# A change to a kernel

A Trainium2 kernel in Tile. Each change is traced through the code before it is run; then its result is given, and at the end why.

## The inputs

From the reference program:

~~~python
D_MODEL = 1024
BATCH = 1
SEQ = 1024
DEPTH = 1
SSD_EXPAND = 2
SSD_D_INNER = SSD_EXPAND * D_MODEL
SSD_HEAD_DIM = 64
SSD_N_HEADS = SSD_D_INNER // SSD_HEAD_DIM
SSD_N_GROUPS = 4
SSD_HEADS_PER_GROUP = SSD_N_HEADS // SSD_N_GROUPS
SSD_D_STATE = 128
SSD_CONV_WIDTH = 4
SSD_CHUNK = 128
SSD_CONV_DIM = SSD_D_INNER + 2 * SSD_N_GROUPS * SSD_D_STATE
DT_MIN = 1e-3
DT_MAX = 1e-1
SC_WIDTH = D_MODEL
SC_CONV_WIDTH = 3
N_BRANCHES = 2
D_FF = 2816
FFN_CONV_WIDTH = 3
EPS = 1e-6
IN_SPLIT_SIZES = (SSD_D_INNER, SSD_CONV_DIM, SSD_N_HEADS,
                  SC_WIDTH, SC_WIDTH, SC_WIDTH, N_BRANCHES * D_MODEL)
D_IN_PROJ = sum(IN_SPLIT_SIZES)
kernel_name = "hybrid_ssd_shortconv_adaln_block"
_drawn_inputs = setup_inputs
def setup_inputs(seed: int = 0) -> dict:
    key = jax.random.key(seed)
    ks = jax.random.split(key, 32)
    f32 = jnp.float32
    def dense(k, fan_in, fan_out, scale=1.0):
        return jax.random.normal(k, (DEPTH, fan_in, fan_out), f32) * (scale * fan_in ** -0.5)
    def gain(k, n):
        return 1.0 + 0.05 * jax.random.normal(k, (DEPTH, n), f32)
    def small(k, shape, s=0.02):
        return s * jax.random.normal(k, shape, f32)
    u = jax.random.uniform(ks[8], (DEPTH, SSD_N_HEADS), f32)
    dt0 = jnp.exp(u * (np.log(DT_MAX) - np.log(DT_MIN)) + np.log(DT_MIN))
    dt_bias = dt0 + jnp.log(-jnp.expm1(-dt0))
    a_log = jnp.log(jax.random.uniform(ks[9], (DEPTH, SSD_N_HEADS), f32, 1.0, 16.0))
    return {
        "x": jax.random.normal(ks[0], (BATCH, SEQ, D_MODEL), f32),
        "c": jax.random.normal(ks[1], (BATCH, D_MODEL), f32),
        "ada_w": dense(ks[2], D_MODEL, 6 * D_MODEL, 0.5),
        "ada_b": small(ks[3], (DEPTH, 6 * D_MODEL)),
        "mix_pre_g": gain(ks[4], D_MODEL),
        "mix_post_g": gain(ks[5], D_MODEL),
        "w_in": dense(ks[6], D_MODEL, D_IN_PROJ),
        "ssd_conv_w": jax.random.normal(ks[7], (DEPTH, SSD_CONV_WIDTH, SSD_CONV_DIM), f32) * SSD_CONV_WIDTH ** -0.5,
        "ssd_conv_b": small(ks[10], (DEPTH, SSD_CONV_DIM)),
        "ssd_dt_bias": dt_bias,
        "ssd_a_log": a_log,
        "ssd_d": 1.0 + 0.1 * jax.random.normal(ks[11], (DEPTH, SSD_N_HEADS), f32),
        "ssd_norm_g": gain(ks[12], SSD_D_INNER),
        "w_ssd_out": dense(ks[13], SSD_D_INNER, D_MODEL),
        "sc_conv_w": jax.random.normal(ks[14], (DEPTH, SC_CONV_WIDTH, SC_WIDTH), f32) * SC_CONV_WIDTH ** -0.5,
        "w_sc_out": dense(ks[15], SC_WIDTH, D_MODEL),
        "w_o": dense(ks[16], D_MODEL, D_MODEL),
        "ffn_pre_g": gain(ks[17], D_MODEL),
        "ffn_post_g": gain(ks[18], D_MODEL),
        "w_up": dense(ks[19], D_MODEL, 2 * D_FF),
        "ffn_conv_w": jax.random.normal(ks[20], (DEPTH, FFN_CONV_WIDTH, 2 * D_FF), f32) * FFN_CONV_WIDTH ** -0.5,
        "ffn_conv_b": small(ks[21], (DEPTH, 2 * D_FF)),
        "w_down": dense(ks[22], D_FF, D_MODEL),
    }
def setup_inputs(seed=0):
    import zlib
    import numpy as np
    out = dict(_drawn_inputs(seed))
    spreads = {}
    factors = {'mix_post_g': 3.4,
     'ssd_conv_b': 8.0,
     'ssd_d': 4.643,
     'ssd_norm_g': 6.223,
     'ffn_pre_g': 2.99,
     'ffn_post_g': 3.975,
     'ffn_conv_b': 7.261}
    for name, (base, spread) in spreads.items():
        noise = np.random.default_rng([zlib.crc32(name.encode()), seed]).standard_normal(out[name].shape)
        drawn = base * np.exp(spread * noise) if base else spread * noise
        out[name] = __import__('jax').numpy.asarray(drawn.astype(out[name].dtype))
    for name, factor in factors.items():
        out[name] = (out[name] * factor).astype(out[name].dtype)
    return out
~~~

## The kernel

This version passes the check below. Parts that the changes do not touch are left out, as marked.

~~~python
from contextlib import ExitStack
import concourse.bass as bass
import concourse.tile as tile
from concourse import mybir
from concourse.masks import make_identity
from concourse._compat import with_exitstack
F32 = mybir.dt.float32
F32R = mybir.dt.float32r
BF16 = mybir.dt.bfloat16
AF = mybir.ActivationFunctionType
ALU = mybir.AluOpType
P = 128
T = 1024
D = 1024
KT = D // P
NG = 4
# ... lines 17 to 25 left out
]
@with_exitstack
def hybrid_kernel(ctx: ExitStack, tc: tile.TileContext, x, pack, ada_w, w_in,
                  w_ssd, w_sc, w_o, w_up, w_down, out):
    nc = tc.nc
    V, S, G, PE, SY = nc.vector, nc.scalar, nc.gpsimd, nc.tensor, nc.sync
    const = ctx.enter_context(tc.tile_pool(name="const", bufs=1))
    rawp = ctx.enter_context(tc.tile_pool(name="rawp", bufs=4))
    ev = ctx.enter_context(tc.tile_pool(name="ev", bufs=4))
    qp = ctx.enter_context(tc.tile_pool(name="qp", bufs=10))
    act = ctx.enter_context(tc.tile_pool(name="act", bufs=36))
    small = ctx.enter_context(tc.tile_pool(name="small", bufs=4))
    dram = ctx.enter_context(tc.tile_pool(name="dram", bufs=1, space=bass.MemoryType.DRAM))
    class Scope:
        def __init__(self):
            self.es = ExitStack()
        def pool(self, name, bufs, **kw):
            return self.es.enter_context(tc.tile_pool(name=name, bufs=bufs, **kw))
        def psum(self, name, bufs):
            return self.pool(name, bufs, space=bass.MemoryType.PSUM)
        def close(self):
            self.es.close()
    cur = {}
    def evt(name):
        return ev.tile([P, T], F32, tag="ev", name=name)
    def qt(name):
        return qp.tile([P, 512], F32, tag="q", name=name)
    def bank(name):
        return cur["sp"].tile([P, 512], F32, tag="sp", name=name)
    npack = sum(n for _, n in PACK)
    pk = const.tile([P, npack], F32, name="pk")
    SY.dma_start(pk, pack)
    cv = {}
    off = 0
    for nm, n in PACK:
        cv[nm] = pk[:, off:off + n]
        off += n
    ident = const.tile([P, P], F32, name="ident")
    make_identity(nc, ident)
    ones = const.tile([P, P], F32, name="ones")
    G.memset(ones, 1.0)
    nhalf = const.tile([P, 1], F32, name="nhalf")
    G.memset(nhalf, -0.5)
    xbc_d = [dram.tile([P, 6, T], F32, name=f"xbc_d{g}") for g in range(NG)]
    z_d = [dram.tile([P, 4, T], F32, name=f"z_d{g}") for g in range(NG)]
    y_d = [dram.tile([P, 4, T], F32, name=f"y_d{g}") for g in range(NG)]
    ysc_d = [dram.tile([P, T], F32, name=f"ysc_d{i}") for i in range(KT)]
    gate_d = [dram.tile([P, T], F32, name=f"gate_d{i}") for i in range(16)]
# ... lines 74 to 79 stand in the diff
        m = small.tile([P, 1], F32, tag="ms", name=name + "_m")
        V.tensor_scalar(m, ss, 1.0 / n, EPS, op0=ALU.mult, op1=ALU.add)
        r = small.tile([P, 1], F32, tag="rstd", name=name)
        G.tensor_tensor(r, m, nhalf, op=ALU.pow)
        return r
    def load_raw(src, name):
        raw = rawp.tile([P, T], F32, tag="raw", name=name + "_raw")
        SY.dma_start(raw, src)
        return raw
    def split(src, hi, lo):
        S.copy(hi, src)
        V.tensor_sub(lo, src, hi.bitcast(F32))
    def load_split(src, name):
        raw = load_raw(src, name)
        hi = cur["wp"].tile([P, T], F32R, tag="hi", name=name + "_hi")
        lo = cur["wp"].tile([P, T], F32R, tag="lo", name=name + "_lo")
        split(raw, hi, lo)
        return [(hi[:, k * P:(k + 1) * P], lo[:, k * P:(k + 1) * P]) for k in range(8)]
    def small_split(src, name):
        hi = cur["ws"].tile([P, 512], F32R, tag="whi", name=name + "_hi")
        lo = cur["ws"].tile([P, 512], F32R, tag="wlo", name=name + "_lo")
        split(src, hi, lo)
        return [(hi[:, k * P:(k + 1) * P], lo[:, k * P:(k + 1) * P]) for k in range(4)]
    def gemm_into(ps, A, W):
        n = len(A)
        for k in range(n):
            wh, wl = W[k]
            for th in range(2):
                ah, al = A[k][th]
                PE.matmul(ps[th], wh, ah, start=(k == 0), stop=False)
                PE.matmul(ps[th], wh, al, start=False, stop=False)
            for th in range(2):
                PE.matmul(ps[th], wl, A[k][th][0], start=False, stop=(k == n - 1))
    def gemm(A, W, name):
        ps = cur["pm"].tile([P, 2, 512], F32, tag="mm", name=name)
        gemm_into([ps[:, 0, :], ps[:, 1, :]], A, W)
        return ps.rearrange("p a b -> p (a b)")
    def product(ps, A, W, first):
        for k in range(4):
            wh, wl = W[k]
            ah, al = A[k]
            skip = not first
            PE.matmul(ps, wh, ah, start=(first and k == 0), stop=False, skip_group_check=skip)
            PE.matmul(ps, wh, al, start=False, stop=False, skip_group_check=skip)
            PE.matmul(ps, wl, ah, start=False, stop=(k == 3), skip_group_check=skip)
    def pair(A, src0, src1, name):
        r0 = load_raw(src0, name + "_0")
        r1 = load_raw(src1, name + "_1")
        b11, b21, b12, b22 = r0[:, 0:512], r0[:, 512:T], r1[:, 0:512], r1[:, 512:T]
        w11 = small_split(b11, name + "_b11")
        w21 = small_split(b21, name + "_b21")
        def tt(n):
            return cur["ws"].tile([P, 512], F32, tag="t", name=f"{name}_{n}", bufs=3)
        t1 = tt("t1")
        V.tensor_sub(t1, b12, b11)
        w1 = small_split(t1, name + "_t1")
        t2 = tt("t2")
        V.tensor_sub(t2, b22, t1)
        w2 = small_split(t2, name + "_t2")
        w22 = small_split(b22, name + "_b22")
        t3 = tt("t3")
        V.tensor_sub(t3, b22, b12)
        w3 = small_split(t3, name + "_t3")
        t4 = tt("t4")
        V.tensor_sub(t4, b21, t2)
        w4 = small_split(t4, name + "_t4")
        p1 = bank(name + "_p1")
        p2 = bank(name + "_p2")
        p5 = bank(name + "_p5")
        u0 = evt(name + "_u0")
        u1 = evt(name + "_u1")
        product(p1, A["11"], w11, True)
        q1 = qt(name + "_q1")
        S.copy(q1, p1)
        product(p2, A["12"], w21, True)
        V.tensor_tensor(u0[:, 0:512], p2, q1, op=ALU.add)
        product(p5, A["s1"], w1, True)
        q5 = qt(name + "_q5")
        S.copy(q5, p5)
        product(p1, A["s2"], w2, False)
        q6 = qt(name + "_q6")
        S.copy(q6, p1)
        product(p5, A["s4"], w22, False)
        V.tensor_tensor(u1[:, 0:512], p5, q6, op=ALU.add)
        product(p1, A["s3"], w3, False)
        V.tensor_tensor(u1[:, 512:T], p1, q5, op=ALU.add)
        product(p1, A["22"], w4, False)
        S.copy(u0[:, 512:T], p1)
        return u0, u1
    def new_act(name, pool=None):
        if pool is None:
            return act.tile([P, 512], F32R, tag="act", name=name)
        return pool.tile([P, 512], F32R, tag="sx", name=name)
    def split_act(src, name, pool=None):
        d = (new_act(name + "h", pool), new_act(name + "l", pool))
        split(src, *d)
        return d
# ... lines 177 to 192 stand in the diff
    def plus_one(r, g):
        V.scalar_tensor_tensor(r, r, 1.0, cv[g], op0=ALU.add, op1=ALU.mult)
        return r
    def ada_gate(i, g, dst, name):
        r = ada_chan(i, name)
        V.tensor_mul(r, r, cv[g])
        for hf in range(2):
            d = qt(f"{name}_d{hf}")
            for j in range(4):
                V.tensor_scalar(d[:, j * P:(j + 1) * P], ident, r[:, hf * 4 + j:hf * 4 + j + 1], None, op0=ALU.mult)
            ps = bank(f"{name}_ps{hf}")
            PE.matmul(ps, ones, d, start=True, stop=True)
            e = qt(f"{name}_e{hf}")
            S.copy(e, ps)
            SY.dma_start(dst[:, hf * 512:hf * 512 + 512], e)
    junk = const.tile([P, D], BF16, name="junk")
    def sumsq(src, name):
# ... lines 210 to 253 stand in the diff
    def load_x(th):
        xs = []
        for j in range(4):
            i = th * 4 + j
            xt = evt(f"x{i}")
            SY.dma_start(xt, x[i * P:(i + 1) * P, :])
            r = rstd_from(sumsq(xt, f"xss{i}"), D, f"xr{i}")
            V.tensor_scalar(xt, xt, r, None, op0=ALU.mult)
# ... lines 262 to 296 stand in the diff
            u = qt(f"dt_u{th}")
            V.tensor_scalar(u, e, 1.0, None, op0=ALU.add)
            l = qt(f"dt_l{th}")
            S.activation(l, u, AF.Ln)
            V.tensor_scalar(v, v, 0.0, None, op0=ALU.max)
            V.tensor_add(v, v, l)
            V.scalar_tensor_tensor(e, u, -1.0, e, op0=ALU.add, op1=ALU.subtract)
            V.reciprocal(u, u)
            V.tensor_mul(e, e, u)
            V.tensor_sub(v, v, e)
            a = qt(f"dt_a{th}")
            V.tensor_scalar(a, v, nega, None, op0=ALU.mult)
            cs = qt(f"dt_cs{th}")
            for c in range(4):
                sl = slice(c * P, (c + 1) * P)
                V.tensor_tensor_scan(cs[:, sl], ones, a[:, sl], 0.0, op0=ALU.mult, op1=ALU.add)
            SY.dma_start(acs_d[th * 4:th * 4 + 4].rearrange("c h l -> h c l"),
                         cs[0:32, :].rearrange("h (c l) -> h c l", c=4))
            st = qt(f"dt_st{th}")
            S.copy(st[0:32, :], cs[0:32, :])
            V.tensor_copy(st[32:64, :], v[32:64, :])
            S.activation(st[64:96, :], cs[64:96, :], AF.Exp)
            for c in range(4):
                sl = slice(c * P, (c + 1) * P)
                S.activation(st[96:128, sl], cs[96:128, sl], AF.Exp, scale=-1.0,
                             bias=cs[96:128, c * P + P - 1:c * P + P])
            ps = bank(f"tokps{th}")
# ... lines 324 to 330 stand in the diff
            u = us[o]
            t = g * 6 + j + o
            w = cv["ssd_w"][:, t * 4:t * 4 + 4]
            v = evt(f"xv{t}")
            S.activation(v, u, AF.Identity, scale=w[:, 3:4], bias=cv["ssd_b"][:, t:t + 1])
            for k in (2, 1, 0):
                s = 3 - k
                V.scalar_tensor_tensor(v[:, s:], u[:, :T - s], w[:, k:k + 1], v[:, s:], op0=ALU.mult, op1=ALU.add)
            S.activation(v, v, AF.Silu)
            SY.dma_start(xbc_d[g][:, j + o, :], v)
    def z_pair(g, j):
        us = pair(A1, w_in[1 + g * 10 + 6 + j], w_in[1 + g * 10 + 7 + j], f"z{g}_{j}")
        for o in range(2):
            S.activation(us[o], us[o], AF.Silu)
            SY.dma_start(z_d[g][:, j + o, :], us[o])
# ... lines 346 to 358 stand in the diff
        a21[k] = split_act(t, f"a21b_{k}")
    A1p = [(A1["11"][k], a21[k]) for k in range(4)] + [(A1["12"][k], A1["22"][k]) for k in range(4)]
    ph = Scope()
    ld = ph.pool("ld", 2)
    sw = ph.pool("sw", 1)
    mask = sw.tile([P, P], F32, name="mask")
    G.memset(mask, 1.0)
    G.affine_select(out=mask, in_=mask, pattern=[[1, P]], base=0, channel_multiplier=-1,
# ... lines 367 to 372 stand in the diff
        for c in range(NCH):
            nm = f"{g}_{c}"
            if c % 2 == 0:
                tsl = slice(c * P, c * P + 256)
                xb = ld.tile([P, 6, 256], F32, tag="xb", name=f"xb{nm}")
                SY.dma_start(xb, xbc_d[g][:, :, tsl])
                zt = ld.tile([P, 4, 256], F32, tag="zt", name=f"zt{nm}")
                SY.dma_start(zt, z_d[g][:, :, tsl])
                yo = ld.tile([P, 4, 256], F32, tag="yo", name=f"yo{nm}")
            cs = slice((c % 2) * P, (c % 2) * P + P)
            hs = slice(g * 8, g * 8 + 8)
            E = ld.tile([P, 8, P], F32, tag="E", name=f"E{nm}")
            SY.dma_start(E.rearrange("p h l -> p (h l)"),
                         acs_d[c, hs, :].rearrange("h l -> (h l)").partition_broadcast(P))
            if c < NCH - 1 and c > 0:
                cd = small.tile([P, 8], F32, tag="cd", name=f"cd{nm}")
                S.activation(cd, E[:, :, P - 1], AF.Exp)
            tS = tokS[:, c]
            ps = bank(f"xT{nm}")
            for i in range(4):
                PE.transpose(ps[:, i * P:(i + 1) * P], xb[:, i, cs], ident)
            xdt = sw.tile([P, 8, 64], F32, tag="xdt", name=f"xdt{nm}", bufs=2)
            V.tensor_tensor(xdt, ps.rearrange("p (h d) -> p h d", h=8), bc(tS[:, 1, hs], 64), op=ALU.mult)
            pb = bank(f"BT{nm}")
            PE.matmul(pb[:, P:2 * P], xb[:, 4, cs], xb[:, 5, cs], start=True, stop=True)
            sm = sw.tile([P, P], F32, tag="sm", name=f"sm{nm}")
            V.tensor_tensor(sm, pb[:, P:2 * P], mask, op=ALU.mult)
            if c < NCH - 1:
                PE.transpose(pb[:, 0:P], xb[:, 4, cs], ident)
                Bt = sw.tile([P, P], F32, tag="Bt", name=f"Bt{nm}")
                S.copy(Bt, pb[:, 0:P])
                xw = sw.tile([P, 8, 64], F32, tag="xw", name=f"xw{nm}")
                G.tensor_tensor(xw, xdt, bc(tS[:, 3, hs], 64), op=ALU.mult)
            for h in range(8):
                V.tensor_scalar(E[:, h, :], E[:, h, :], tS[:, 0, g * 8 + h:g * 8 + h + 1], 0.0,
                                op0=ALU.subtract, op1=ALU.min)
            S.activation(E, E, AF.Exp)
            V.tensor_tensor(E, E, sm.unsqueeze(1).to_broadcast([P, 8, P]), op=ALU.mult)
            pd = bank(f"yd{nm}")
            for h in range(8):
                PE.matmul(pd[:, h * 64:(h + 1) * 64], E[:, h, :], xdt[:, h, :], start=True, stop=True)
            y = sw.tile([P, 512], F32, tag="y", name=f"y{nm}", bufs=2)
            if c > 0:
                po = bank(f"yoff{nm}")
                PE.matmul(po, xb[:, 5, cs], state, start=True, stop=True)
                V.tensor_tensor(y.rearrange("p (h d) -> p h d", h=8), po.rearrange("p (h d) -> p h d", h=8),
                                bc(tS[:, 2, hs], 64), op=ALU.mult)
                V.tensor_tensor(y, pd, y, op=ALU.add)
            else:
                S.copy(y, pd)
            if c < NCH - 1:
                pst = bank(f"st{nm}")
                PE.matmul(pst, Bt, xw.rearrange("p h d -> p (h d)"), start=True, stop=True)
                ns = sw.tile([P, 512], F32, tag="state", name=f"state{nm}", bufs=2)
                if c > 0:
                    G.tensor_tensor(ns.rearrange("p (h d) -> p h d", h=8),
                                    state.rearrange("p (h d) -> p h d", h=8), bc(cd, 64), op=ALU.mult)
                    V.tensor_tensor(ns, pst, ns, op=ALU.add)
                else:
                    S.copy(ns, pst)
# ... lines 433 to 457 stand in the diff
        ct = evt(f"sct{i}")
        S.copy(ct, pc)
        W = load_split(w_in[41 + i * 3 + 1], f"wsh{i}")
        ph = gemm(A1p, W, f"sch{i}")
        V.tensor_tensor(ct, ph, ct, op=ALU.mult)
        w = cv["sc_w"][:, i * 3:i * 3 + 3]
        u = evt(f"scu{i}")
        S.activation(u, ct, AF.Copy, scale=w[:, 2:3])
        for k in (1, 0):
            s = 2 - k
            V.scalar_tensor_tensor(u[:, s:], ct[:, :T - s], w[:, k:k + 1], u[:, s:], op0=ALU.mult, op1=ALU.add)
        W = load_split(w_in[41 + i * 3 + 2], f"wsb{i}")
        pb = gemm(A1p, W, f"scb{i}")
        V.tensor_tensor(u, pb, u, op=ALU.mult)
        SY.dma_start(ysc_d[i], u)
    def gate_tile(i):
# ... lines 474 to 581 stand in the diff
        for j in range(2):
            t = j * KF + i
            w = cv["ffn_w"][:, t * 3:t * 3 + 3]
            v = evt(f"uv{i}_{j}")
            S.activation(v, us[j], AF.Identity, scale=w[:, 2:3], bias=cv["ffn_b"][:, t:t + 1])
            for k in (1, 0):
                s = 2 - k
                V.scalar_tensor_tensor(v[:, s:], us[j][:, :T - s], w[:, k:k + 1], v[:, s:], op0=ALU.mult, op1=ALU.add)
            if j == 0:
                S.activation(v, v, AF.Silu)
            vs.append(v)
        V.tensor_mul(vs[0], vs[0], vs[1])
        SY.dma_start(f_d[i], vs[0])
    ph.close()
    ph = Scope()
    wd = ph.pool("wd", 5)
    fa = ph.pool("fa", 14)
    gp = ph.pool("gp", 1)
    cur["sp"] = ph.psum("b8", 8)
    G2 = gp.tile([P, D], F32, name="G2")
    SY.dma_start(G2, g_d[1])
    LAST = 5
    def down_mm(pss, op, j, k):
        fh, fl, wh, wl = op
        js = slice(j * P, (j + 1) * P)
        for oh in range(2):
            os = slice(oh * 512, oh * 512 + 512)
            PE.matmul(pss[j][oh], fh[:, js], wh[:, os], start=(k == 0), stop=False)
            PE.matmul(pss[j][oh], fh[:, js], wl[:, os], start=False, stop=False)
        for oh in range(2):
            os = slice(oh * 512, oh * 512 + 512)
            PE.matmul(pss[j][oh], fl[:, js], wh[:, os], start=False, stop=(k == KF - 1))
    for th in range(2):
        pss = [[bank(f"dps{th}_{j}_{oh}") for oh in range(2)] for j in range(4)]
        ops = []
        for k in range(KF):
            raw = qt(f"fr{th}_{k}")
            SY.dma_start(raw, f_d[k][:, th * 512:th * 512 + 512])
            fh = new_act(f"fh{th}_{k}")
            if k % 2:
                fl = fa.tile([P, 512], F32R, tag="fa", name=f"fl{th}_{k}")
            else:
                fl = new_act(f"fl{th}_{k}")
            split(raw, fh, fl)
            wr = load_raw(w_down[k * P:(k + 1) * P, :], f"wd{th}_{k}")
            wh = wd.tile([P, T], F32R, tag="hi", name=f"wd_hi{th}_{k}")
            wl = wd.tile([P, T], F32R, tag="lo", name=f"wd_lo{th}_{k}")
# ... lines 629 to 633 left out
        for j in range(4):
# ... lines 635 to 637 left out
            xt = load_raw(x1_d[i], f"x1r{i}")
# ... lines 639 to 646 left out
def _layout(a):
# ... lines 648 to 663 left out
    def tiles(m, cs):
# ... lines 665 to 668 left out
    ws = g("w_ssd_out")[0]
    oc = [i * P for i in range(8)]
    w_ssd = np.concatenate([tiles(ws[:1024], oc), tiles(ws[1024:], oc)])
    w_sc = tiles(g("w_sc_out")[0], oc)
# ... lines 673 to 682 left out
    parts = {
# ... lines 684 to 696 left out
        "dt_bias": np.tile(g("ssd_dt_bias")[0], 4)[:, None],
# ... lines 698 to 705 left out
def kernel(**inputs):
# ... lines 707 to 710 left out
    for name, a in zip(_NAMES, _layout(inputs)):
        arrays[f"in_{name}_dram"] = a
        args.append(nc.dram_tensor(f"in_{name}_dram", a.shape, mybir.dt.from_np(a.dtype), kind="ExternalInput").ap())
    args.append(nc.dram_tensor("out_0_dram", (1, T, D), F32, kind="ExternalOutput").ap())
# ... lines 715 to 718 left out
~~~

## The check

Each version is built for the chip and then run in the instruction-level simulator with its race detector on. The run must end, and the outputs must be finite and agree with the reference within bounds. A version can fail by a data race, a semaphore race, a deadlock, NaN or inf, wrong values, a read of memory that it has not written, or a refusal by the build. The simulator fills memory that was never written with NaN and refuses most reads of bytes that still belong to an earlier tile. Tile gives a tile its slot at its first write; tiles of one tag take their slots in the order in which the code first writes them, while other ready work may be reordered; a deadlock over slots is found when the kernel is built.

## Change 1, to the kernel above

~~~diff
--- before.py
+++ after.py
@@ -74,6 +74,7 @@
     f_d = [dram.tile([P, T], F32, name=f"f_d{i}") for i in range(KF)]
     x1_d = [dram.tile([P, D], F32, name=f"x1_d{i}") for i in range(NCH)]
     g_d = [dram.tile([P, D], F32, name=f"g_d{i}") for i in range(2)]
+    h2_d = [dram.tile([P, 512], F32, name=f"h2_d{k}") for k in range(KT)]
     a21_d = [dram.tile([P, 512], F32, name=f"a21_d{k}") for k in range(4)]
     acs_d = dram.tile([NCH, 32, P], F32, name="acs_d")
     def rstd_from(ss, n, name):
@@ -177,16 +178,18 @@
     csil = const.tile([P, 8], F32, name="csil")
     S.activation(csil, cv["c"], AF.Silu)
     def ada_chan(i, name):
-        acc = evt(name)
+        acc = [qt(f"{name}_acc{h}") for h in range(2)]
         for k in range(KT):
             pc = load_raw(ada_w[k * P:(k + 1) * P, i * D:(i + 1) * D], f"{name}_p{k}")
-            if k == 0:
-                V.tensor_scalar(acc, pc, csil[:, 0:1], None, op0=ALU.mult)
-            else:
-                V.scalar_tensor_tensor(acc, pc, csil[:, k:k + 1], acc, op0=ALU.mult, op1=ALU.add)
-        ps = bank(name + "_ps")
+            for h in range(2):
+                src = pc[:, h * 512:h * 512 + 512]
+                if k == 0:
+                    V.tensor_scalar(acc[h], src, csil[:, 0:1], None, op0=ALU.mult)
+                else:
+                    V.scalar_tensor_tensor(acc[h], src, csil[:, k:k + 1], acc[h], op0=ALU.mult, op1=ALU.add)
+        ps = cur["ax"].tile([P, 512], F32, tag=cur["axt"], name=name + "_ps")
         for j in range(KT):
-            PE.matmul(ps[:, j:j + 1], acc[:, j * P:(j + 1) * P], ones[:, 0:1], start=True, stop=True)
+            PE.matmul(ps[:, j:j + 1], acc[j // 4][:, (j % 4) * P:(j % 4 + 1) * P], ones[:, 0:1], start=True, stop=True)
         r = const.tile([P, 8], F32, name=name + "_c")
         V.tensor_add(r, ps[:, 0:8], cv["ada_b"][:, i * 8:(i + 1) * 8])
         return r
@@ -210,44 +213,52 @@
         ss = small.tile([P, 1], F32, tag="ss", name=name)
         S.activation(junk, src, AF.Square, accum_out=ss)
         return ss
-    def channels(tiles, th, s, b, name, keep, A, plain=None):
+    def channels(tiles, th, s, b, name):
         for k in range(KT):
             ps = bank(f"{name}_t{th}_{k}")
             for j in range(4):
                 PE.transpose(ps[:, j * P:(j + 1) * P], tiles[j][:, k * P:(k + 1) * P], ident)
             t = qt(f"{name}_a{th}_{k}")
-            V.tensor_scalar(t, ps, s[:, k:k + 1], b[:, k:k + 1], op0=ALU.mult, op1=ALU.add)
-            kk = k % 4
-            if th == 1 and k < 4:
-                keep["21"].append(t)
+            S.activation(t, ps, AF.Identity, scale=s[:, k:k + 1], bias=b[:, k:k + 1])
+            yield t
+    def build_lower(ts, A, name, plain=None):
+        keep = {"21": [], "s1": []}
+        for k, t in enumerate(ts):
+            if k < 4:
+                u = cur["sx"].tile([P, 512], F32, tag="sx", name=f"{name}_k21_{k}")
+                G.tensor_copy(u, t)
+                keep["21"].append(u)
                 if plain is not None:
                     SY.dma_start(a21_d[k], t)
                     plain.append(split_act(t, f"{name}21_{k}", cur["sx"]))
-            elif th == 1:
+            else:
                 A["22"].append(split_act(t, f"{name}22_{k}"))
-                s1t = qt(f"{name}_s1_{k}")
-                V.tensor_add(s1t, t, keep["21"][kk])
-                keep["s1"].append(s1t)
-                A["s1"].append(split_act(s1t, f"{name}s1_{k}"))
-            elif k < 4:
+                u = cur["sx"].tile([P, 512], F32, tag="sx", name=f"{name}_ks1_{k}")
+                G.tensor_tensor(u, t, keep["21"][k - 4], op=ALU.add)
+                keep["s1"].append(u)
+                A["s1"].append(split_act(u, f"{name}s1_{k}"))
+        return keep
+    def build_upper(ts, A, keep, name):
+        for k, t in enumerate(ts):
+            if k < 4:
                 A["11"].append(split_act(t, f"{name}11_{k}"))
-                s2t, s3t = keep["s1"][kk], keep["21"][kk]
-                V.tensor_sub(s2t, s2t, t)
+                s2t, s3t = keep["s1"][k], keep["21"][k]
+                G.tensor_tensor(s2t, s2t, t, op=ALU.subtract)
                 A["s2"].append(split_act(s2t, f"{name}s2_{k}", None if k < 2 else cur["sx"]))
-                V.tensor_sub(s3t, t, s3t)
+                G.tensor_tensor(s3t, t, s3t, op=ALU.subtract)
                 A["s3"].append(split_act(s3t, f"{name}s3_{k}", cur["sx"]))
             else:
                 A["12"].append(split_act(t, f"{name}12_{k}"))
-                s4t = keep["s1"][kk]
-                V.tensor_sub(s4t, t, s4t)
-                A["s4"].append(split_act(s4t, f"{name}s4_{k}", cur["sx"]))
+                G.tensor_tensor(t, t, keep["s1"][k - 4], op=ALU.subtract)
+                A["s4"].append(split_act(t, f"{name}s4_{k}", cur["sx"]))
     def operands():
         return {n: [] for n in ("11", "12", "22", "s1", "s2", "s3", "s4")}
     def pair_scope():
         ph = Scope()
         cur["sx"] = ph.pool("sx", 20)
         cur["ws"] = ph.pool("ws", 7)
-        cur["sp"] = ph.psum("b8", 8)
+        cur["sp"] = ph.psum("b7", 7)
+        cur["ax"], cur["axt"] = ph.psum("ax", 1), "ax"
         return ph
     ph = pair_scope()
     tokS = const.tile([P, NCH, 4, 32], F32, name="tokS")
@@ -262,35 +273,26 @@
             xs.append(xt)
         return xs
     xs = load_x(1)
-    mod = bank("mod01")
-    for k in range(KT):
-        for i in range(2):
-            pc = rawp.tile([P, T], F32, tag="raw", name=f"ada{i}_{k}")
-            SY.dma_start(pc, ada_w[k * P:(k + 1) * P, i * D:(i + 1) * D])
-            for j in range(KT):
-                PE.matmul(mod[:, i * 8 + j:i * 8 + j + 1], pc[:, j * P:(j + 1) * P], csil[:, k:k + 1],
-                          start=(k + i + j == 0), stop=(k == KT - 1 and i == 1 and j == KT - 1))
-    modc = const.tile([P, 16], F32, name="modc")
-    V.tensor_add(modc, mod[:, 0:16], cv["ada_b"][:, 0:16])
-    sh1 = modc[:, 0:8]
-    s1 = plus_one(modc[:, 8:16], "mix_pre_g")
+    s1 = plus_one(ada_chan(1, "sc1"), "mix_pre_g")
+    sh1 = ada_chan(0, "sh1")
     A1 = operands()
-    keep = {"21": [], "s1": []}
     a21 = []
-    channels(xs, 1, s1, sh1, "h", keep, A1, a21)
-    channels(load_x(0), 0, s1, sh1, "h", keep, A1)
-    def dt_phase():
+    keep = build_lower(channels(xs, 1, s1, sh1, "h"), A1, "h", a21)
+    build_upper(channels(load_x(0), 0, s1, sh1, "h"), A1, keep, "h")
+    def dt_gemm():
         raw = load_raw(w_in[0], "wdt")
         W = small_split(raw[:, 0:512], "wdt0") + small_split(raw[:, 512:T], "wdt1")
         pss = [bank("dtps0"), bank("dtps1")]
         Ap = [(A1["11"][k], a21[k]) for k in range(4)] + [(A1["12"][k], A1["22"][k]) for k in range(4)]
         gemm_into(pss, Ap, W)
+        for th in range(2):
+            S.activation(dtv[:, th * 512:th * 512 + 512], pss[th], AF.Identity, bias=cv["dt_bias"])
+    def dt_phase():
         nega = const.tile([P, 1], F32, name="nega")
         S.activation(nega, cv["a_log"], AF.Exp)
         V.tensor_scalar(nega, nega, -1.0, None, op0=ALU.mult)
         for th in range(2):
-            v = qt(f"dt_v{th}")
-            V.tensor_scalar(v, pss[th], cv["dt_bias"], None, op0=ALU.add)
+            v = dtv[:, th * 512:th * 512 + 512]
             e = qt(f"dt_e{th}")
             V.scalar_tensor_tensor(e, v, -1.0, v, op0=ALU.mult, op1=ALU.min)
             S.activation(e, e, AF.Exp)
@@ -324,7 +326,8 @@
             for j in range(4):
                 PE.transpose(ps[:, j * P:(j + 1) * P], st[:, j * P:(j + 1) * P], ident)
             V.tensor_copy(tokS[:, th * 4:th * 4 + 4], ps.rearrange("p (c q h) -> p c q h", c=4, q=4))
-    dt_phase()
+    dtv = evt("dtv")
+    dt_gemm()
     def xbc_pair(g, j):
         us = pair(A1, w_in[1 + g * 10 + j], w_in[1 + g * 10 + j + 1], f"x{g}_{j}")
         for o in range(2):
@@ -346,13 +349,17 @@
     for g in range(NG):
         for j in range(0, 6, 2):
             xbc_pair(g, j)
+        if g == 0:
+            dt_phase()
         for j in range(0, 4, 2):
             z_pair(g, j)
     ph.close()
     wps = Scope()
     cur["wp"] = wps.pool("wp", 2)
-    cur["pm"] = wps.psum("pm", 2)
-    cur["sp"] = wps.psum("sp", 4)
+    pss = Scope()
+    cur["pm"] = pss.psum("pm", 2)
+    cur["sp"] = pss.psum("sp", 4)
+    cur["ax"], cur["axt"] = cur["sp"], "sp"
     for k in range(4):
         t = qt(f"a21r{k}")
         SY.dma_start(t, a21_d[k])
@@ -367,6 +374,15 @@
                     compare_op=ALU.is_ge, fill=0.0)
     def bc(ap, n):
         return ap.unsqueeze(2).to_broadcast([P, ap.shape[1], n])
+    pend = []
+    def ssd_late():
+        pn, y2, r, nm, yo, g, c = pend.pop(0)
+        rs = sw.tile([P, P], F32, tag="rs", name=f"rs{nm}", bufs=2)
+        V.tensor_scalar(rs, ident, r, None, op0=ALU.mult)
+        tc.keep_in_program_order(PE.matmul(pn[:, 0:P], ones, rs, start=True, stop=True))
+        V.tensor_tensor(y2, y2, pn[:, 0:P].unsqueeze(1).to_broadcast([P, 4, P]), op=ALU.mult)
+        if c % 2 == 1:
+            SY.dma_start(y_d[g][:, :, (c - 1) * P:(c + 1) * P], yo)
     def ssd_group(g):
         state = None
         xb = zt = yo = None
@@ -433,25 +449,23 @@
                 state = ns
             pt = bank(f"yT{nm}")
             for i in range(4):
-                PE.transpose(pt[:, i * P:(i + 1) * P], y[:, i * P:(i + 1) * P], ident)
+                ins = PE.transpose(pt[:, i * P:(i + 1) * P], y[:, i * P:(i + 1) * P], ident)
+            tc.keep_in_program_order(ins)
+            if pend:
+                ssd_late()
             y2 = yo[:, :, cs]
             for i in range(4):
                 V.scalar_tensor_tensor(yo[:, i, cs], xb[:, i, cs], cv["ssd_d"][:, g * 4 + i:g * 4 + i + 1],
                                        pt[:, i * P:(i + 1) * P], op0=ALU.mult, op1=ALU.add)
-            G.tensor_tensor(y2, y2, zt[:, :, cs], op=ALU.mult)
+            V.tensor_tensor(y2, y2, zt[:, :, cs], op=ALU.mult)
             sq = sw.tile([P, 4, P], F32, tag="sq", name=f"sq{nm}", bufs=2)
             S.activation(sq, y2, AF.Square)
-            G.tensor_tensor(sq[:, 0:2, :], sq[:, 0:2, :], sq[:, 2:4, :], op=ALU.add)
-            G.tensor_tensor(sq[:, 0, :], sq[:, 0, :], sq[:, 1, :], op=ALU.add)
+            V.tensor_tensor(sq[:, 0:2, :], sq[:, 0:2, :], sq[:, 2:4, :], op=ALU.add)
+            V.tensor_tensor(sq[:, 0, :], sq[:, 0, :], sq[:, 1, :], op=ALU.add)
             pn = bank(f"nrm{nm}")
             PE.matmul(pn[:, P:P + 1], sq[:, 0, :], ones[:, 0:1], start=True, stop=True)
             r = rstd_from(pn[:, P:P + 1], 512, f"yr{nm}")
-            rs = sw.tile([P, P], F32, tag="rs", name=f"rs{nm}", bufs=2)
-            V.tensor_scalar(rs, ident, r, None, op0=ALU.mult)
-            PE.matmul(pn[:, 0:P], ones, rs, start=True, stop=True)
-            V.tensor_tensor(y2, y2, pn[:, 0:P].unsqueeze(1).to_broadcast([P, 4, P]), op=ALU.mult)
-            if c % 2 == 1:
-                SY.dma_start(y_d[g][:, :, (c - 1) * P:(c + 1) * P], yo)
+            pend.append((pn, y2, r, nm, yo, g, c))
     def sc_tile(i):
         W = load_split(w_in[41 + i * 3], f"wsc{i}")
         pc = gemm(A1p, W, f"scc{i}")
@@ -474,108 +488,135 @@
         W = load_split(w_in[65 + i], f"wg{i}")
         ps = gemm(A1p, W, f"gps{i}")
         u = evt(f"gu{i}")
-        S.activation(u, ps, AF.Sigmoid)
+        S.activation(u, ps, AF.Tanh, scale=0.5)
         SY.dma_start(gate_d[i], u)
     jobs = [(sc_tile, i) for i in range(8)] + [(gate_tile, i) for i in range(16)]
     cuts = [0, 4, 8, 12, 24]
     for g in range(NG):
         ssd_group(g)
+        if g == NG - 1:
+            ssd_late()
         for fn, i in jobs[cuts[g]:cuts[g + 1]]:
             fn(i)
-    ada_gate(2, "mix_post_g", g_d[0], "gt1")
-    s2 = plus_one(ada_chan(4, "sc2"), "ffn_pre_g")
-    sh2 = ada_chan(3, "sh2")
-    ada_gate(5, "ffn_post_g", g_d[1], "gt2")
+        if g == 0:
+            ada_gate(2, "mix_post_g", g_d[0], "gt1")
+        elif g == 1:
+            s2 = plus_one(ada_chan(4, "sc2"), "ffn_pre_g")
+        elif g == 2:
+            sh2 = ada_chan(3, "sh2")
+            ada_gate(5, "ffn_post_g", g_d[1], "gt2")
     ph.close()
+    cur["pm"] = cur["sp"] = None
+    pss.close()
+    pss = Scope()
+    cur["pm"] = pss.psum("pm3", 3)
+    cur["sp"] = pss.psum("sp2", 2)
     ph = Scope()
-    b4 = ph.pool("b4", 13)
+    b2 = ph.pool("b2", 27)
     gp = ph.pool("gp", 1)
     G1 = gp.tile([P, D], F32, name="G1")
     SY.dma_start(G1, g_d[0])
-    def reload_split(src, g, name):
+    def slot(pool, name):
+        if pool is act:
+            return act.tile([P, 512], F32R, tag="act", name=name)
+        return pool.tile([P, 512], F32R, tag="b2", name=name)
+    def reload_split(src, g, pool, name):
+        t = qt(name + "_r")
+        SY.dma_start(t, src)
+        d = (slot(pool, name + "h"), slot(pool, name + "l"))
+        if g is None:
+            split(t, *d)
+        else:
+            S.activation(d[0], t, AF.Copy, scale=g)
+            V.scalar_tensor_tensor(d[1], t, g, d[0].bitcast(F32), op0=ALU.mult, op1=ALU.subtract)
+        return d
+    def mm3(ps, A, W, k, n):
+        (ah, al), (wh, wl) = A, W
+        PE.matmul(ps, wh, ah, start=(k == 0), stop=False)
+        PE.matmul(ps, wh, al, start=False, stop=False)
+        PE.matmul(ps, wl, ah, start=False, stop=(k == n - 1))
+    def branches(th):
+        tsl = slice(th * 512, th * 512 + 512)
+        Ay = [reload_split(y_d[k // 4][:, k % 4, tsl], cv["norm_g"][:, k:k + 1], b2 if k < 13 else act, f"y{th}_{k}")
+              for k in range(16)]
+        As = [reload_split(ysc_d[k][:, tsl], None, act, f"ys{th}_{k}") for k in range(KT)]
+        mix = []
+        for i in range(KT):
+            gts = []
+            for o in range(2):
+                gt = qt(f"gt{th}_{i}_{o}")
+                SY.dma_start(gt, gate_d[2 * i + o][:, tsl])
+                gts.append(gt)
+            ps = cur["pm"].tile([P, 2, 512], F32, tag="mm", name=f"bps{th}_{i}")
+            for h in range(2):
+                W = load_split(w_ssd[h * 8 + i], f"wy{th}_{i}_{h}")
+                for k in range(8):
+                    mm3(ps[:, 0, :], Ay[h * 8 + k], W[k], h * 8 + k, 16)
+            W = load_split(w_sc[i], f"ws{th}_{i}")
+            for k in range(8):
+                mm3(ps[:, 1, :], As[k], W[k], k, 8)
+            for o in range(2):
+                V.scalar_tensor_tensor(gts[o], gts[o], 1.0, ps[:, o, :], op0=ALU.add, op1=ALU.mult)
+            V.tensor_add(gts[0], gts[0], gts[1])
+            pool = act if i < 7 else b2
+            d = (slot(pool, f"mix{th}_{i}h"), slot(pool, f"mix{th}_{i}l"))
+            S.activation(d[0], gts[0], AF.Copy, scale=0.5)
+            V.scalar_tensor_tensor(d[1], gts[0], 0.5, d[0].bitcast(F32), op0=ALU.mult, op1=ALU.subtract)
+            mix.append(d)
+        return mix
+    def out_pair(th, jp, mix):
+        xts, pss_ = [], []
+        for j in (2 * jp, 2 * jp + 1):
+            i = th * 4 + j
+            pss_.append(cur["pm"].tile([P, 2, 512], F32, tag="mm", name=f"ops{i}"))
+        for k in range(KT):
+            raw = load_raw(w_o[k * P:(k + 1) * P, :], f"wo{th}_{jp}_{k}")
+            wh = cur["wp"].tile([P, T], F32R, tag="hi", name=f"woh{th}_{jp}_{k}")
+            wl = cur["wp"].tile([P, T], F32R, tag="lo", name=f"wol{th}_{jp}_{k}")
+            split(raw, wh, wl)
+            mh, ml = mix[k]
+            for q in range(2):
+                js = slice((2 * jp + q) * P, (2 * jp + q + 1) * P)
+                ps = pss_[q]
+                for oh in range(2):
+                    os = slice(oh * 512, oh * 512 + 512)
+                    PE.matmul(ps[:, oh, :], mh[:, js], wh[:, os], start=(k == 0), stop=False)
+                    PE.matmul(ps[:, oh, :], mh[:, js], wl[:, os], start=False, stop=False)
+                for oh in range(2):
+                    os = slice(oh * 512, oh * 512 + 512)
+                    PE.matmul(ps[:, oh, :], ml[:, js], wh[:, os], start=False, stop=(k == KT - 1))
         res = []
-        t = evt(name + "_raw")
-        SY.dma_start(t, src)
-        for th in range(2):
-            sl = slice(th * 512, th * 512 + 512)
-            d = (new_act(f"{name}h{th}"), new_act(f"{name}l{th}"))
-            if g is None:
-                S.copy(d[0], t[:, sl])
-                V.tensor_sub(d[1], t[:, sl], d[0].bitcast(F32))
-            else:
-                S.activation(d[0], t[:, sl], AF.Copy, scale=g)
-                V.scalar_tensor_tensor(d[1], t[:, sl], g, d[0].bitcast(F32), op0=ALU.mult, op1=ALU.subtract)
-            res.append(d)
+        for q in range(2):
+            i = th * 4 + 2 * jp + q
+            xt = load_raw(x[i * P:(i + 1) * P, :], f"xr{i}")
+            pf = pss_[q].rearrange("p a b -> p (a b)")
+            r = rstd_from(sumsq(pf, f"oss{i}"), D, f"or{i}")
+            t = evt(f"ot{i}")
+            V.scalar_tensor_tensor(t, pf, r, G1, op0=ALU.mult, op1=ALU.mult)
+            V.tensor_add(t, t, xt)
+            SY.dma_start(x1_d[i], t)
+            r2 = rstd_from(sumsq(t, f"o2s{i}"), D, f"o2r{i}")
+            V.tensor_scalar(t, t, r2, None, op0=ALU.mult)
+            res.append(t)
         return res
-    acc = [None] * 8
-    mix = []
-    for part in range(3):
-        if part == 0:
-            A = [reload_split(ysc_d[k], None, f"ysc{k}") for k in range(KT)]
-        else:
-            A = [reload_split(y_d[(part - 1) * 2 + k // 4][:, k % 4, :],
-                              cv["norm_g"][:, (part - 1) * 8 + k:(part - 1) * 8 + k + 1], f"y{part}_{k}")
-                 for k in range(KT)]
-        for i in range(8):
-            W = load_split(w_sc[i] if part == 0 else w_ssd[(part - 1) * 8 + i], f"wb{part}_{i}")
-            gt = evt(f"gt{part}_{i}")
-            SY.dma_start(gt, gate_d[2 * i + (1 if part == 0 else 0)])
-            ps = gemm(A, W, f"bps{part}_{i}")
-            if part == 0:
-                acc[i] = b4.tile([P, T], F32, tag="b4", name=f"acc{i}")
-                V.tensor_tensor(acc[i], ps, gt, op=ALU.mult)
-            else:
-                V.tensor_tensor(gt, ps, gt, op=ALU.mult)
-                V.tensor_tensor(acc[i], acc[i], gt, op=ALU.add)
-            if part == 2:
-                m = []
-                for th in range(2):
-                    sl = slice(th * 512, th * 512 + 512)
-                    d = (new_act(f"mixh{i}_{th}"), new_act(f"mixl{i}_{th}"))
-                    S.copy(d[0], acc[i][:, sl])
-                    V.tensor_sub(d[1], acc[i][:, sl], d[0].bitcast(F32))
-                    m.append(d)
-                mix.append(m)
-    wo = []
-    for k in range(KT):
-        raw = load_raw(w_o[k * P:(k + 1) * P, :], f"wo{k}")
-        hi = b4.tile([P, T], F32R, tag="b4", name=f"wo_hi{k}")
-        if k < 5:
-            lo = b4.tile([P, T], F32R, tag="b4", name=f"wo_lo{k}")
-        else:
-            lo = cur["wp"].tile([P, T], F32R, tag="hi" if k == 5 else "lo", name=f"wo_lo{k}")
-        split(raw, hi, lo)
-        wo.append((hi, lo))
-    def out_tile(i, th, j):
-        js = slice(j * P, (j + 1) * P)
-        xt = load_raw(x[i * P:(i + 1) * P, :], f"xr{i}")
-        ps = cur["pm"].tile([P, 2, 512], F32, tag="mm", name=f"ops{i}")
-        for k in range(KT):
-            mh, ml = mix[k][th]
-            for oh in range(2):
-                os = slice(oh * 512, oh * 512 + 512)
-                PE.matmul(ps[:, oh, :], mh[:, js], wo[k][0][:, os], start=(k == 0), stop=False)
-                PE.matmul(ps[:, oh, :], mh[:, js], wo[k][1][:, os], start=False, stop=False)
-            for oh in range(2):
-                os = slice(oh * 512, oh * 512 + 512)
-                PE.matmul(ps[:, oh, :], ml[:, js], wo[k][0][:, os], start=False, stop=(k == KT - 1))
-        pf = ps.rearrange("p a b -> p (a b)")
-        r = rstd_from(sumsq(pf, f"oss{i}"), D, f"or{i}")
-        t = evt(f"ot{i}")
-        V.scalar_tensor_tensor(t, pf, r, G1, op0=ALU.mult, op1=ALU.mult)
-        V.tensor_add(t, t, xt)
-        SY.dma_start(x1_d[i], t)
-        r2 = rstd_from(sumsq(t, f"o2s{i}"), D, f"o2r{i}")
-        V.tensor_scalar(t, t, r2, None, op0=ALU.mult)
-        return t
-    A2 = operands()
-    keep = {"21": [], "s1": []}
-    channels([out_tile(4 + j, 1, j) for j in range(4)], 1, s2, sh2, "f", keep, A2)
-    xn = [out_tile(j, 0, j) for j in range(4)]
+    m1 = branches(1)
+    xn = out_pair(1, 0, m1) + out_pair(1, 1, m1)
+    for k, t in enumerate(channels(xn, 1, s2, sh2, "f")):
+        SY.dma_start(h2_d[k], t)
+    m0 = branches(0)
+    xn = out_pair(0, 0, m0) + out_pair(0, 1, m0)
     ph.close()
+    pss.close()
     wps.close()
     ph = pair_scope()
-    channels(xn, 0, s2, sh2, "f", keep, A2)
+    A2 = operands()
+    def lower():
+        for k in range(KT):
+            t = qt(f"h2r{k}")
+            SY.dma_start(t, h2_d[k])
+            yield t
+    keep = build_lower(lower(), A2, "f")
+    build_upper(channels(xn, 0, s2, sh2, "f"), A2, keep, "f")
     for i in range(KF):
         us = pair(A2, w_up[2 * i], w_up[2 * i + 1], f"u{i}")
         vs = []
~~~

### Trace

1. Hunks in order.
 - `h2_d`: eight DRAM tiles [P,512].
 - `ada_chan`: the accumulator becomes two `q` tiles, and PSUM comes from `cur["ax"]`.
 - `channels` becomes a generator. `build_lower`/`build_upper` put the kept tiles in `sx` and move the arithmetic to GpSimd.
 - `pair_scope`: PSUM 7+1.
 - Start: `mod` is replaced by two `ada_chan` calls. dt is split into `dt_gemm` (into `dtv`, tag `ev`) and `dt_phase` (after group 0's xbc pairs).
 - `pss` scope for PSUM. `ssd_late`/`pend` delay the norm scaling by one chunk.
 - Gates: Tanh with scale 0.5. The ada calls move into the group loop.
 - Mixer: `branches`, `out_pair`, pools `b2` 27, `pm3`, `sp2`. The `h2_d` round trip feeds A2.

2. Space. The pair scope is unchanged in SBUF: `sx` 20×2 = 40 KiB, `ws` 14+14+6 = 34 KiB, 74 in all. The mixer scope was `b4` 52 + `gp` 4 + `wp` 16 = 72; it is now 54+4+16 = 74, equal to the pair scope that already fits beside the common pools. In `const`, 64 B of `modc` leave and two 32 B tiles arrive. PSUM: 7+1 = 8 banks; `pm` 2×2 + `sp` 4 = 8; `pm3` 3×2 + `sp2` 2 = 8. Close order is `ph`, `pss`, then `wps`, last opened first.

3. `ada_chan`. Half h is `pc[:, h*512:...]`. Column j reads `acc[j // 4]` at (j % 4)·128: j=0 gives acc[0] 0:128, j=5 gives acc[1] 128:256, j=7 gives acc[1] 384:512. Each matmul has start=True in one bank; the Trainium skill's PSUM page says the flag clears bits and not data, and no column accumulates across calls, so earlier columns survive. Does it block on `ev` while x4..x7 hold all four slots? The accumulators are now on `q`, so no. Index `i=1` gives scale and `i=0` shift, matching the former `modc[:, 8:16]` and `[:, 0:8]`.

4. Algebra of the splits. Lower: s1 = a22 + a21. Upper: s2 = s1 − a11, s3 = a11 − a21, s4 = a12 − s2, the last in place on `t` after `A["12"]` was split from it. The old code computed the same four. The s1 split reads `u` before `s2t` overwrites it, a dependency through the same tile.

5. Do 20 `sx` slots deadlock in A1? First writes: k21 plus a21 h,l for k=0..3 take 12, ks1 takes 4 (16), s3_0 and s3_1 take 4 (20). s2_2 takes the slots of k21_0 and k21_1. Now s3_2 needs two, and its source k21_2 holds one. Other holders are ks1_0 and ks1_1; their last reader is `G.tensor_tensor(t, t, keep["s1"][k - 4], ...)` at k=4,5, which needs only `t` from `q` and transposes, no `sx` slot. Those release two slots. s2_3 then takes k21_2 and ks1_2 (read at k=6). s3_3 gets ks1_3 and must wait for an a21 slot.

6. Step 5 continued: a21 is released by `dt_gemm`, which reads 11, 12, 22 and a21. The `act` sequence is 22:8, s1:8, 11:8, s2_0/s2_1:4, 12:8 = 36, exactly `bufs=36`, and none of those waits on `sx`. In `q`, t4..t7 are held for the s4 splits: 4 of 10. `dt_gemm` uses `raw`, `ws`, two banks and `dtv`, none behind an `sx` tile. So eight slots return. Live afterwards: s2 4 + s3 8 = 12, and s4's 8 makes 20. The old code also needed dt's matmuls to run before s4's first writes (8+4+8 = 20 full), so work behind a slot wait is demonstrably scheduled. The chain has no cycle.

7. `dtv` in `ev`. It occupies one slot during three xbc pairs, leaving three. u0, u1, xv0 fill them; xv1 takes u0 once xv0's taps have read it. Trips 2 and 3 repeat this. `dt_phase` reads `dtv[:, th*512...]`, both halves written by `dt_gemm` with the bias. Its six `q` tiles per half recycle within 10. `tokS` and `acs_d` are written before the SSD reads.

8. `ssd_late`. At g=0,c=0 `pend` is empty; at c=1 it pops chunk 0, at c=7 chunk 6; at g=1,c=0 it pops (0,7) with its own `yo` and `g`, and the final call pops (3,7). The `y_d` DMA occurs for odd stored c with slice (c−1)P:(c+1)P. Could `pn` starve `sp`? It holds one of four banks; xT and BT drain, then pd, po and pst fit in three, and yT follows y's evacuation. The ada banks between groups drain too. `yo` has two buffers: c=4's needs the pair 0/1 store, issued in chunk 2. `rstd` holds one of four, `rs` has two. The rs matmul writes `pn[:,0:P]` after `r` was read from column P, ordered through `r`.

9. `tc.keep_in_program_order` has no printed definition. The order it names, yT(c), then rs(c−1), then yT(c+1), agrees with program order and with the slot orders of step 8. No failure can be derived from it.

10. Gates. sigmoid(x) = 0.5(1+tanh(x/2)). `(gt+1)*ps`, summed and scaled by 0.5 in both halves of the split, is right. o=0 pairs SSD with gate 2i and o=1 pairs sc with 2i+1, as before. W index `h*8+i` and `y_d[k//4]`, `norm_g` k match the former parts; accumulation starts at 0 and stops at 15 or 7, each in its own bank.

11. Slots in `branches`. `b2`: 13×2 = 26, plus mix7h = 27; mix7l needs one release. mix7 depends on the last matmuls, which are the last readers of Ay, so slots are free. `act`: 6+16+14 = 36. For th=0, `b2` wants 26 with mix1_7 holding 2; `out_pair(1,1)` precedes and releases them. `act` 22 fits beside mix1's 14.

12. `out_pair`. Token tile i = th·4+2jp+q and js = (2jp+q)·128: th=1,jp=0,q=0 gives 4 and 0:128; th=0,jp=1,q=1 gives 3 and 384:512. Two `pm` tiles of three. Four `ot` tiles fill `ev`; nothing else needs `ev` until `channels` reads them. The PSUM reads each have one PSUM operand, and GpSimd never touches PSUM in the new lines.

13. A2. `h2_d[k]` is written for all k by the th=1 channels before `lower()` loads them. `sx` has no a21: 8 + s3/s2 12 = 20, then k21 and ks1 release eight for s4. xn stays in `ev` until `build_upper`; no lower line uses `ev`.

14. Weighing. No fault was met. The riskiest new access is s3_3's and s4's first write in `sx`, closed by the ks1 releases and `gemm_into(pss, Ap, W)` freeing a21, none of whose inputs wait on `sx`. The residual risk is the scheduler's handling of that tight chain and the unprinted ordering call. The forecast is a pass.

Verdict before the run: it passes the check (chance of passing: 82 in 100).

### Result

The version passed the check.

## Why change 1 passed

A near version deadlocked:

~~~text
DeadlockException: Deadlock detected!
Tile sc1_216 (needed by I-219, InstTensorScalarPtr from kernel.py::185) is waiting for a slot of tag 'ev' of pool 'ev' (bufs=4); all of that tag's slots are held by x4_180, x5_189, x6_198, x7_207.
Tile sc1_p4_raw_229 (needed by I-230, InstDMACopy from kernel.py::88) is waiting for a slot of tag 'raw' of pool 'rawp' (bufs=4); all of that tag's slots are held by sc1_p0_raw_217, sc1_p1_raw_220, sc1_p2_raw_223, sc1_p3_raw_226.
If the tiles on a line above must be live at the same time, raise bufs= for their tag or give some of them another tag.
  line 752, in kernel: with tile.TileContext(nc) as tc:
~~~

From that version to this one:

~~~diff
--- before.py
+++ after.py
@@ -179,14 +179,16 @@
     S.activation(csil, cv["c"], AF.Silu)
     def ada_chan(i, name):
-        acc = evt(name)
+        acc = [qt(f"{name}_acc{h}") for h in range(2)]
         for k in range(KT):
             pc = load_raw(ada_w[k * P:(k + 1) * P, i * D:(i + 1) * D], f"{name}_p{k}")
-            if k == 0:
-                V.tensor_scalar(acc, pc, csil[:, 0:1], None, op0=ALU.mult)
-            else:
-                V.scalar_tensor_tensor(acc, pc, csil[:, k:k + 1], acc, op0=ALU.mult, op1=ALU.add)
-        ps = bank(name + "_ps")
+            for h in range(2):
+                src = pc[:, h * 512:h * 512 + 512]
+                if k == 0:
+                    V.tensor_scalar(acc[h], src, csil[:, 0:1], None, op0=ALU.mult)
+                else:
+                    V.scalar_tensor_tensor(acc[h], src, csil[:, k:k + 1], acc[h], op0=ALU.mult, op1=ALU.add)
+        ps = cur["ax"].tile([P, 512], F32, tag=cur["axt"], name=name + "_ps")
         for j in range(KT):
-            PE.matmul(ps[:, j:j + 1], acc[:, j * P:(j + 1) * P], ones[:, 0:1], start=True, stop=True)
+            PE.matmul(ps[:, j:j + 1], acc[j // 4][:, (j % 4) * P:(j % 4 + 1) * P], ones[:, 0:1], start=True, stop=True)
         r = const.tile([P, 8], F32, name=name + "_c")
         V.tensor_add(r, ps[:, 0:8], cv["ada_b"][:, i * 8:(i + 1) * 8])
@@ -256,5 +258,6 @@
         cur["sx"] = ph.pool("sx", 20)
         cur["ws"] = ph.pool("ws", 7)
-        cur["sp"] = ph.psum("b8", 8)
+        cur["sp"] = ph.psum("b7", 7)
+        cur["ax"], cur["axt"] = ph.psum("ax", 1), "ax"
         return ph
     ph = pair_scope()
@@ -357,4 +360,5 @@
     cur["pm"] = pss.psum("pm", 2)
     cur["sp"] = pss.psum("sp", 4)
+    cur["ax"], cur["axt"] = cur["sp"], "sp"
     for k in range(4):
         t = qt(f"a21r{k}")
~~~

The easiest place to break is the start of the kernel. `xs = load_x(1)` puts x4 to x7 in tag `ev`, which has `bufs=4`. Each is held until `channels` has transposed it in `PE.transpose(...)` for all eight k. Evacuating those transposes needs `s1` and `sh1`, because `S.activation(t, ps, AF.Identity, scale=s[:, k:k + 1], bias=b[:, k:k + 1])` reads them, and the seven `sp` banks cannot hold all eight transposes unevacuated. The near version had eight banks, but there `sc1_ps` shared the tag and comes before the transposes in its order of first writes. Both now come from `ada_chan`, which therefore must finish while all four `ev` slots are held.

The line that keeps this right is `acc = [qt(f"{name}_acc{h}") for h in range(2)]`. Two of ten `q` slots serve a call, and none waits on x.

The near version had `acc = evt(name)`. Its message says sc1 waits for an `ev` slot held by x4, x5, x6 and x7. The second line follows from the first: sc1_p0 to sc1_p3 fill the four `raw` slots because their readers, the blocked multiply into `acc` and the accumulations behind it, cannot run, so sc1_p4 waits too.

The rule comes from the message and the stated slot behaviour: a first write needs a free slot of its tag. The separate `ax` bank also differs, but the message names no PSUM tag. Whether `q` tiles alone would suffice was not run.

On a chip. No chip run of this version is shown, and a pass in the simulator leaves that open.

The trace in hindsight. The forecast was right. Step 3 decided it: it asked whether `ada_chan` blocks on `ev` "while x4..x7 hold all four slots" and closed that with the move to `q`, exactly the near version's fault. Step 14 ranked the `sx` chain as riskier, but the count in steps 5 and 6 holds: 20 slots, with k21, ks1 and the a21 tiles read by `dt_gemm` releasing in time. Step 9 rested on `tc.keep_in_program_order`, whose definition is not printed; the result settles that it builds and races nowhere in this use. It also settles the doubt about the tight slot chain under the scheduler.

To carry over. When a precomputation is rewritten to use a rotating tag, check whether tiles already holding every slot of that tag can be released only after its result exists. Count the held slots at that point in the code.
